# A change to a kernel

A Trainium2 kernel in Tile. Each change is traced through the code before it is run; then its result is given, and at the end why.

## The inputs

From the reference program:

~~~python
D_MODEL = 2048
BATCH = 1
SEQ = 256
DEPTH = 1
HEAD_DIM = 128
N_ATTN_HEADS = 8
ATTN_WIDTH = N_ATTN_HEADS * HEAD_DIM
N_CONV_GROUPS = 8
CONV_CH = N_CONV_GROUPS * HEAD_DIM
MIX_WIDTH = ATTN_WIDTH + CONV_CH
IN_COLS = 3 * ATTN_WIDTH + 2 * CONV_CH
CONV_K = 31
MOBA_BLOCK = 256
MOBA_TOPK = 3
Q_CHUNK = 128
D_FF = -(-8 * D_MODEL // (3 * 256)) * 256
N_MOD = 6
RMS_EPS = 1e-6
LN_EPS = 1e-5
NEG_INF = -1e30
kernel_name = 'hybrid_conv_moba_block'
_drawn_inputs = setup_inputs
def setup_inputs(seed: int = 0) -> dict:
    key = jax.random.key(seed)
    ks = jax.random.split(key, 18)
    def nrm(k, shape, s):
        return jax.random.normal(k, shape, jnp.float32) * s
    L, D = DEPTH, D_MODEL
    return {
        'x': nrm(ks[0], (BATCH, SEQ, D), 1.0),
        'c': nrm(ks[1], (BATCH, D), 1.0),
        'ada_w': nrm(ks[2], (L, D, N_MOD * D), 0.5 * D ** -0.5),
        'ada_b': nrm(ks[3], (L, N_MOD * D), 0.02),
        'mix_pre_g': 1.0 + nrm(ks[4], (L, D), 0.02),
        'mix_post_g': 1.0 + nrm(ks[5], (L, D), 0.02),
        'w_in': nrm(ks[6], (L, D, IN_COLS), D ** -0.5),
        'conv_w': nrm(ks[7], (L, CONV_K, CONV_CH), CONV_K ** -0.5),
        'conv_b': nrm(ks[8], (L, CONV_CH), 0.02),
        'conv_ln_g': 1.0 + nrm(ks[9], (L, CONV_CH), 0.02),
        'conv_ln_b': nrm(ks[10], (L, CONV_CH), 0.02),
        'w_out': nrm(ks[11], (L, MIX_WIDTH, D), MIX_WIDTH ** -0.5),
        'ffn_pre_g': 1.0 + nrm(ks[12], (L, D), 0.02),
        'ffn_post_g': 1.0 + nrm(ks[13], (L, D), 0.02),
        'w_gate': nrm(ks[14], (L, D, D_FF), D ** -0.5),
        'w_up': nrm(ks[15], (L, D, D_FF), D ** -0.5),
        'w_down': nrm(ks[16], (L, D_FF, D), D_FF ** -0.5),
    }
def setup_inputs(seed=0):
    import zlib
    import numpy as np
    out = dict(_drawn_inputs(seed))
    spreads = {}
    factors = {'mix_pre_g': 8.0,
     'mix_post_g': 8.0,
     'conv_b': 21.736,
     'conv_ln_g': 35.452,
     'conv_ln_b': 36.734,
     'ffn_pre_g': 22.328,
     'ffn_post_g': 32.511}
    for name, (base, spread) in spreads.items():
        noise = np.random.default_rng([zlib.crc32(name.encode()), seed]).standard_normal(out[name].shape)
        drawn = base * np.exp(spread * noise) if base else spread * noise
        out[name] = __import__('jax').numpy.asarray(drawn.astype(out[name].dtype))
    for name, factor in factors.items():
        out[name] = (out[name] * factor).astype(out[name].dtype)
    return out
~~~

## The kernel

This version passes the check below. Parts that the changes do not touch are left out, as marked.

~~~python
import heapq
from collections import deque
from contextlib import ExitStack
import concourse.bass as bass
import concourse.tile as tile
from concourse import mybir
from concourse._compat import with_exitstack
from concourse.masks import make_causal_mask, make_identity
F32 = mybir.dt.float32
F32R = mybir.dt.float32r
AF = mybir.ActivationFunctionType
ALU = mybir.AluOpType
AX = mybir.AxisListType
P = 128
D = 2048
NT = 2
KB = 16
NH = 8
AW = 1024
CCH = 1024
CT = 8
TAPS = 31
DFF = 5632
HALO = TAPS - 1
RMS_EPS = 1e-6
LN_EPS = 1e-5
SCALE = 128.0 ** -0.5
NEG = -1e30
SH1, SC1, G1, SH2, SC2, G2 = range(6)
CFG = {
    "raw": 4, "wh": 5, "wl": 4, "t2": 4, "heads": 2, "acc": 2,
    "nw": 2,
    "nact": 0,
    "mode": {SC1: "pppp", SH1: "pppp", G1: "pppp", SC2: "pppp", SH2: "pppp", G2: "dddd"},
    "qkv": ((0, 0, 4), (0, 4, 8), (0, 8, 12), (0, 12, 16)),
    "parts": ((0, 1, 2, 3), (4, 5, 6, 7), (8, 9, 10)),
    "g1_from": 0, "c_from": 0, "g2_from": 8,
}
class Slots:
    def __init__(self, tiles):
        self.free = deque(tiles)
class Buf:
    def __init__(self, pool):
        self.pool, self.t, self.left = pool, None, 0
class Task:
    __slots__ = ("eng", "cost", "prio", "emit", "bufs", "lag", "wait", "succ", "seq", "done")
class Plan:
    HOP = 0.12
    def __init__(self):
        self.tasks = []
        self.wq, self.aq = deque(), deque()
    def add(self, eng, cost, prio, emit, deps=(), bufs=(), lag=0.0):
        t = Task()
        t.eng, t.cost, t.prio, t.emit, t.bufs, t.lag = eng, cost, prio, emit, list(bufs), lag
        t.wait, t.succ, t.seq, t.done = 0, [], len(self.tasks), False
        for d in set(x for x in deps if x is not None):
            d.succ.append(t)
            t.wait += 1
        for b in t.bufs:
            b.left += 1
        self.tasks.append(t)
        return t
    @staticmethod
    def can(t):
        need = {}
        for b in t.bufs:
            if b.t is None:
                need[b.pool] = need.get(b.pool, 0) + 1
        return all(len(p.free) >= n for p, n in need.items())
    def order(self, nw):
        out, events, ready = [], [], {}
        busy = {}
        n = [0]
        state = {"w_out": 0}
        def push(at, kind, t):
            n[0] += 1
            heapq.heappush(events, (at, n[0], kind, t))
        def arm(t, at):
            push(at, "ready", t)
        def start(t, now):
            for b in t.bufs:
                if b.t is None:
                    b.t = b.pool.free.popleft()
            out.append(t)
            busy[t.eng] = True
            push(now + t.cost, "free", t)
            push(now + t.cost + t.lag, "done", t)
        def pick_dma(now):
            w = self.wq[0] if self.wq else None
            a = self.aq[0] if self.aq else None
            a_ok = a is not None and a["t"].wait == 0 and self.can(a["t"])
            w_ok = w is not None and self.can(w["t"])
            ahead = sum(1 for x in state.setdefault("open", []) if not x.done)
# ... lines 94 to 109 left out
        for t in self.tasks:
            ready.setdefault(t.eng, [])
            if t.wait == 0 and t.eng != "DMA":
                arm(t, 0.0)
        now = 0.0
        left = len(self.tasks)
        while True:
            for eng, q in ready.items():
# ... lines 118 to 131 left out
                for h in held:
                    heapq.heappush(q, h)
            if not events:
                break
            now = events[0][0]
            while events and events[0][0] <= now + 1e-9:
                _, _, kind, t = heapq.heappop(events)
                if kind == "ready":
                    heapq.heappush(ready[t.eng], (t.prio, t.seq, t))
                elif kind == "free":
                    busy[t.eng] = False
                else:
                    t.done = True
                    left -= 1
                    for b in t.bufs:
                        b.left -= 1
                        if b.left == 0:
                            b.pool.free.append(b.t)
                    for s in t.succ:
                        s.wait -= 1
                        if s.wait == 0 and s.eng != "DMA":
                            arm(s, now + (0.02 if s.eng == t.eng else self.HOP))
        self.span = now
        if left:
            for e, q in ready.items():
                print(e, [(round(p_, 3), t.emit.__qualname__, [b.t is not None for b in t.bufs]) for p_, _, t in sorted(q)[:4]])
        assert left == 0, "the plan stops with %d tasks left" % left
        return out
class Job:
    def __init__(self, pool, stat, kdeps, evac):
        self.stat, self.kdeps, self.evac = stat, kdeps, evac
        self.ps = [Buf(pool) for _ in range(NT)]
        self.n = 0
@with_exitstack
def block_kernel(ctx, tc, x, c, ada_w, ada_b, mix_pre_g, mix_post_g, w_in, conv_w, conv_b,
                 ln_g, ln_b, w_out, ffn_pre_g, ffn_post_g, w_gate, w_up, w_down, out):
    nc = tc.nc
    ada_w, w_in, w_out, w_gate, w_up, w_down = (w[0] for w in (ada_w, w_in, w_out, w_gate, w_up, w_down))
    x, out, conv_w = x[0], out[0], conv_w[0]
    sb = ctx.enter_context(tc.tile_pool(name="sb", bufs=1))
    pp = ctx.enter_context(tc.tile_pool(name="pp", bufs=1, space=bass.MemoryType.PSUM))
    ctx.enter_context(tc.manual_schedule())
    def sbt(shape, name, dt=F32):
        return sb.tile(shape, dt, name=name)
    raw_pool = Slots([sbt([P, 4, 512], "raw%d" % i) for i in range(CFG["raw"])])
    wh_pool = Slots([sbt([P, 2, 512], "wh%d" % i, F32R) for i in range(CFG["wh"])])
    wl_pool = Slots([sbt([P, 2, 512], "wl%d" % i, F32R) for i in range(CFG["wl"])])
    t2_pool = Slots([sbt([P, 512], "t2_%d" % i) for i in range(CFG["t2"])])
    hd_pool = Slots([sbt([P, 512], "hd%d" % i) for i in range(CFG["heads"])])
    ac_pool = Slots([sbt([P, 512], "ac%d" % i) for i in range(CFG["acc"])])
    br_pool = Slots([sbt([1, 512], "brow")])
    pa_pool = Slots([pp.tile([P, 512], F32, name="pa%d" % i) for i in range(4)])
    pt_pool = Slots([pp.tile([P, 512], F32, name="pt%d" % i) for i in range(4)])
    shapes = {
        "hT": ("A", [P, 2, KB, 256], F32R), "y1": ("A", [P, NT, D], F32), "h2": ("A", [P, 2, KB, 256], F32R),
        "ag": ("AG", [P, NT, 2 * CCH], F32), "prod": ("AG", [P, 2, CT, 256], F32),
        "mixc": ("AG", [P, 2, CT, 256], F32R), "hid0": ("AG", [P, KB, 256], F32R),
        "xt": ("X", [P, NT, D], F32), "mixa": ("X", [P, 2, NH, 256], F32R), "hid1": ("X", [P, KB, 256], F32R),
        "qkv": ("Q", [P, NT, 3 * AW], F32), "y2": ("Q", [P, NT, D], F32),
        "conv": ("CV", [P, CT * (256 + HALO) + CT * 256], F32), "x1": ("CV", [P, NT, D], F32),
    }
    made = {}
    def T(name):
        if name not in made:
            tag, shape, dt = shapes[name]
            made[name] = sb.tile(shape, dt, tag="slot" + tag, name=name)
        return made[name]
# ... lines 199 to 203 left out
    def f32(ap):
        return ap.bitcast(F32)
    def wsrc(w, row, col):
        return w[row:row + 512, col:col + 512].rearrange("(k p) n -> p k n", p=P)
    setf = gain
    rows = setf[:, 0:128]
    r = 0
    col_of = {}
    for name, src, n in (("c", c, 16), ("mpg", mix_pre_g, 16), ("fpg", ffn_pre_g, 16),
                         ("cb", conv_b, 8), ("lg", ln_g, 8), ("lb", ln_b, 8)):
        (nc.sync if name == "c" else nc.gpsimd).dma_start(rows[r:r + n, :], src.rearrange("o (a b) -> (o a) b", b=P))
        col_of[name] = (r, r + n)
        r += n
# ... lines 217 to 219 left out
    ident = sbt([P, P], "ident")
# ... lines 221 to 237 left out
    stats = sbt([P, 64], "stats")
    s1, b1, s2, b2 = (sbt([P, KB], n) for n in ("s1", "b1", "s2", "b2"))
# ... lines 240 to 251 left out
    def gcol(name, i, n=1):
        a = col_of[name][0] + i
        return cols[:, a:a + n]
    plan = Plan()
    add = plan.add
    def act(o, i, f=AF.Copy, **kw):
        return lambda: nc.scalar.activation(get(o), get(i), f, **kw)
    def get(a):
        return a() if callable(a) else a
    def rsqrt_task(dst, src, deps, prio, parts=None):
        if parts is not None:
            deps = [add("DVE", 0.1, prio, lambda: nc.vector.reduce_sum(dst, parts, axis=AX.X), deps)]
            src = dst
        def f():
            nc.gpsimd.tensor_scalar(dst, src, 1.0 / D, RMS_EPS, op0=ALU.mult, op1=ALU.add)
            nc.gpsimd.tensor_tensor(dst, dst, mhalf[:, 0:1], op=ALU.pow)
        return add("POOL", 0.5, prio, f, deps)
    r1, rs1 = [], []
    for t in range(NT):
        def ld(t=t):
            nc.scalar.dma_start(T("xt")[:, t, :], x[P * t:P * t + P, :])
# ... lines 273 to 276 left out
        r1.append(q)
    def ada(m, q, before, after=0, prio=0.5, deps0=()):
        mode = CFG["mode"][m][q]
        acc = Buf(ac_pool)
        ps = Buf(pt_pool) if mode == "p" else None
        prev = None
        for kq in range(4):
            raw = Buf(raw_pool)
            load = add("DMA", 2.92, 0, lambda kq=kq, raw=raw: nc.sync.dma_start(raw.t, wsrc(ada_w, 512 * kq, m * D + 512 * q)), bufs=[raw], lag=2.0)
            plan.aq.append({"t": load, "before": before, "after": after})
            if mode == "p":
                def f(kq=kq, raw=raw):
                    for k in range(4):
                        nc.tensor.matmul(ps.t[32 * k:32 * k + 32, :], cpad[:, 4 * kq + k, :], raw.t[:, k, :],
                                         start=kq == 0, stop=kq == 3, tile_position=(0, 32 * k), skip_group_check=True)
                prev = add("PE", 1.03, prio, f, [load, prev], [raw, ps])
            else:
                def f(kq=kq, raw=raw):
                    for k in range(4):
                        s = cact[:, 4 * kq + k:4 * kq + k + 1]
                        if kq == 0 and k == 0:
                            nc.vector.tensor_scalar(acc.t, raw.t[:, k, :], s, None, op0=ALU.mult)
                        else:
                            nc.vector.scalar_tensor_tensor(acc.t, raw.t[:, k, :], s, acc.t, op0=ALU.mult, op1=ALU.add)
                prev = add("DVE", 2.4, prio, f, [load, prev], [raw, acc])
        if mode == "p":
            prev = add("ACT", 0.55, prio, lambda: nc.scalar.activation(acc.t, ps.t, AF.Copy), [prev], [ps, acc])
        pt = Buf(pt_pool)
        if m in (G1, G2):
            br = Buf(br_pool)
            a = add("POOL", 1.1, prio, lambda: nc.gpsimd.dma_start(br.t, ada_b[:, m * D + 512 * q:m * D + 512 * q + 512]), [prev], [br], lag=2.5)
            a = add("DVE", 0.6, prio, lambda: nc.vector.tensor_add(acc.t[0:1, :], acc.t[0:1, :], br.t), [a], [br, acc])
            a = add("PE", 0.86, prio, lambda: nc.tensor.matmul(pt.t, ones, acc.t, start=True, stop=True), [a], [pt, acc])
            g = gain[:, 512 * q:512 * q + 512]
            return add("DVE", 0.63, prio, lambda: nc.vector.tensor_mul(g, g, pt.t), [a] + list(deps0), [pt])
        def sums():
            for j in range(4):
                nc.tensor.matmul(pt.t[:, j:j + 1], acc.t[:, P * j:P * j + P], ones[:, 0:1], start=True, stop=True)
        a = add("PE", 0.42, prio, sums, [prev], [pt, acc])
        def fin():
            bias = adab[:, 16 * m + 4 * q:16 * m + 4 * q + 4]
            if m in (SH1, SH2):
                dst = b1 if m == SH1 else b2
                nc.vector.tensor_add(dst[:, 4 * q:4 * q + 4], pt.t[:, 0:4], bias)
            else:
                dst, g = (s1, "mpg") if m == SC1 else (s2, "fpg")
                d = dst[:, 4 * q:4 * q + 4]
                nc.vector.tensor_add(d, pt.t[:, 0:4], bias)
                nc.vector.scalar_tensor_tensor(d, d, 1.0, gcol(g, 4 * q, 4), op0=ALU.add, op1=ALU.mult)
        return add("DVE", 0.25, prio, fin, [a], [pt])
    def h_chunk(q, src, dst, rs, rdeps, s, b, sdeps, prio, before):
        xn = []
        for t in range(NT):
            z = Buf(t2_pool)
            a = add("ACT", 0.55, prio, lambda t=t, z=z: nc.scalar.activation(z.t, T(src)[:, t, 512 * q:512 * q + 512], AF.Copy, scale=rs[t]), rdeps + before, [z])
            xn.append((z, a))
        outs = []
        for half in range(2):
            pt, hf = Buf(pt_pool), Buf(t2_pool)
            kb = 4 * q + 2 * half
            def turn(pt=pt, half=half):
                for k in range(2):
                    for t in range(NT):
                        nc.tensor.transpose(pt.t[:, 256 * k + P * t:256 * k + P * t + P],
                                            xn[t][0].t[:, P * (2 * half + k):P * (2 * half + k) + P], ident)
            a = add("PE", 0.45, prio, turn, [xn[0][1], xn[1][1]], [pt, xn[0][0], xn[1][0]])
            def scale(pt=pt, hf=hf, kb=kb):
                for k in range(2):
                    sl = slice(256 * k, 256 * k + 256)
                    nc.vector.tensor_scalar(hf.t[:, sl], pt.t[:, sl], s[:, kb + k:kb + k + 1], b[:, kb + k:kb + k + 1], op0=ALU.mult, op1=ALU.add)
            def high(pt=pt, kb=kb):
                for k in range(2):
                    nc.scalar.activation(T(dst)[:, 0, kb + k, :], pt.t[:, 256 * k:256 * k + 256], AF.Identity,
                                         bias=b[:, kb + k:kb + k + 1], scale=s[:, kb + k:kb + k + 1])
            e1 = add("ACT", 0.8, prio, high, [a] + sdeps, [pt])
            e2 = add("DVE", 0.9, prio, scale, [a] + sdeps, [pt, hf])
            e3 = add("DVE", 0.6, prio, lambda hf=hf, kb=kb: nc.vector.tensor_sub(
                T(dst)[:, 1, kb:kb + 2, :], hf.t.rearrange("p (k n) -> p k n", k=2), f32(T(dst)[:, 0, kb:kb + 2, :])), [e1, e2], [hf])
            outs.append([e1, e3])
        return outs
    last_mm = [None]
    nw = [0]
    def weights(w, row0, col, kbs, job):
        for i in range(0, len(kbs), 4):
            raw = Buf(raw_pool)
            load = add("DMA", 2.92, 0, lambda raw=raw, i=i: nc.sync.dma_start(raw.t, wsrc(w, row0 + P * kbs[i], col)), bufs=[raw], lag=2.0)
            for u in range(2):
                wh, wl = Buf(wh_pool), Buf(wl_pool)
                p = 1.0 + 1e-4 * nw[0]
                a = add("ACT", 0.95, p, lambda raw=raw, u=u, wh=wh: nc.scalar.activation(wh.t, raw.t[:, 2 * u:2 * u + 2, :], AF.Copy), [load], [raw, wh])
                b = add("DVE", 1.135, p, lambda raw=raw, u=u, wh=wh, wl=wl: nc.vector.tensor_sub(wl.t, raw.t[:, 2 * u:2 * u + 2, :], f32(wh.t)), [a], [raw, wh, wl])
                ks = kbs[i + 2 * u:i + 2 * u + 2]
                fin = i + 4 >= len(kbs) and u == 1
                first = job.n == 0
                job.n += 1
                def mm(ks=ks, wh=wh, wl=wl, first=first, fin=fin):
                    for j, kb in enumerate(ks):
                        for t in range(NT):
                            hi, lo = job.stat(kb, t)
                            st, en = first and j == 0, fin and j == 1
                            nc.tensor.matmul(job.ps[t].t, hi, wh.t[:, j, :], start=st, stop=False)
                            nc.tensor.matmul(job.ps[t].t, hi, wl.t[:, j, :], start=False, stop=False)
                            nc.tensor.matmul(job.ps[t].t, lo, wh.t[:, j, :], start=False, stop=en)
                deps = [b, last_mm[0]]
                for kb in ks:
                    deps += job.kdeps(kb)
                last_mm[0] = add("PE", 2.6, 3.0, mm, deps, [wh, wl] + job.ps)
            plan.wq.append({"t": load, "i": nw[0], "end": b})
            nw[0] += 1
        if job.evac is not None:
            return job.evac(job, last_mm[0])
    H1 = {}
    def stat(name):
        return lambda kb, t: (T(name)[:, 0, kb, P * t:P * t + P], T(name)[:, 1, kb, P * t:P * t + P])
    h_stat, h2_stat = stat("hT"), stat("h2")
    def h1_deps(kb):
        return H1[kb // 4][(kb % 4) // 2]
    def put(dst, job, last, first, prio=0.0):
        ts = []
        for t in range(NT):
            if first:
                ts.append(add("ACT", 0.55, prio, lambda t=t: nc.scalar.activation(dst(t), job.ps[t].t, AF.Copy), [last], [job.ps[t]]))
            else:
                ts.append(add("DVE", 0.63, prio, lambda t=t: nc.vector.tensor_add(dst(t), dst(t), job.ps[t].t), [last], [job.ps[t]]))
        return ts
    AGD = {}
    U = {}
    def ag_evac(q, kind, j):
        def f(job, last):
            AGD[kind, j] = put(lambda t: T("ag")[:, t, CCH * kind + 512 * j:CCH * kind + 512 * j + 512], job, last, q == 0)
            if q == 3 and kind == 1:
                glu(j)
        return f
    def glu(j):
        us = []
        for t in range(NT):
            def part(kind, t=t):
                return T("ag")[:, t, CCH * kind + 512 * j:CCH * kind + 512 * j + 512]
            e = add("ACT", 0.55, 0.3, lambda part=part: nc.scalar.activation(part(1), part(1), AF.Sigmoid), [AGD[1, j][t]])
            us.append(add("DVE", 0.6, 0.3, lambda part=part: nc.vector.tensor_mul(part(0), part(0), part(1)), [e, AGD[0, j][t]]))
        for pair in range(2):
            pt = Buf(pt_pool)
            ct = 4 * j + 2 * pair
            def turn(pt=pt, ct=ct):
                for k in range(2):
                    for t in range(NT):
                        nc.tensor.transpose(pt.t[:, 256 * k + P * t:256 * k + P * t + P], T("ag")[:, t, P * (ct + k):P * (ct + k) + P], ident)
            a = add("PE", 0.45, 0.3, turn, us, [pt])
            U[ct] = U[ct + 1] = add("ACT", 0.55, 0.3, lambda pt=pt, ct=ct: nc.scalar.activation(
                upad[:, ct:ct + 2, HALO:], pt.t.rearrange("p (k n) -> p k n", k=2), AF.Copy), [a], [pt])
    def conv():
        nv = CT - CFG["nact"]
        prev = {}
        for g0 in (0, 4):
# ... lines 431 to 434 left out
                def f(i=i, g0=g0, g1=g1):
                    for k in range(g0, g1):
                        w = taps[:, k, i:i + 1]
                        if i == 0:
                            nc.vector.tensor_scalar(cacc[:, k, :], upad[:, k, 0:256], w, gcol("cb", k), op0=ALU.mult, op1=ALU.add)
                        else:
                            nc.vector.scalar_tensor_tensor(cacc[:, k, :], upad[:, k, i:i + 256], w, cacc[:, k, :], op0=ALU.mult, op1=ALU.add)
# ... lines 442 to 448 left out
                def sc(i=i):
                    for k in range(nv, CT):
                        w = taps[:, k, i:i + 1]
                        if i == 0:
                            nc.scalar.activation(cacc[:, k, :], upad[:, k, 0:256], AF.Identity, bias=gcol("cb", k), scale=w)
                        else:
                            nc.scalar.activation(T("prod")[:, i % 2, k, :], upad[:, k, i:i + 256], AF.Copy, scale=w)
                a = add("ACT", 0.4 * CFG["nact"], 5.0 + 0.001 * i, sc, us + [pv[i % 2]])
                if i:
                    pa = add("DVE", 0.28 * CFG["nact"] + 0.07, 5.0 + 0.001 * i, lambda i=i: nc.vector.tensor_add(
                        cacc[:, nv:], cacc[:, nv:], T("prod")[:, i % 2, nv:]), [a, pa])
# ... lines 460 to 464 left out
    def wide(ap, n):
        return ap.unsqueeze(1).to_broadcast([P, n, 256])
    MIXC = {}
    def layer_norm(cdone):
        pr_ = 0.4
        pairs = [slice(2 * i, 2 * i + 2) for i in range(CT // 2)]
        pm = Buf(pt_pool)
        def mean():
            for t in range(CT):
                nc.tensor.matmul(pm.t[:, 0:256], lnavg, cacc[:, t, :], start=t == 0, stop=t == CT - 1)
# ... lines 475 to 477 left out
            b = add("DVE", 0.63, pr_, lambda pr=pr: nc.vector.tensor_sub(cacc[:, pr], cacc[:, pr], wide(pm.t[:, 0:256], 2)), [a], [pm])
# ... lines 479 to 481 left out
        def var():
            for k in range(CT):
                for t in range(NT):
                    nc.tensor.matmul(pv[t].t[:, 0:1], lnt[:, k, P * t:P * t + P], lnavg[:, 0:1], start=k == 0, stop=k == CT - 1)
        a = add("PE", 1.0, pr_, var, sq, pv)
        def veps():
            for t in range(NT):
                nc.vector.tensor_scalar(v[:, t:t + 1], pv[t].t[:, 0:1], LN_EPS, None, op0=ALU.add)
# ... lines 490 to 492 left out
        def spread():
            for t in range(NT):
                nc.tensor.matmul(pb.t[:, P * t:P * t + P], v[:, t:t + 1].to_broadcast([P, P]), ident, start=True, stop=True)
# ... lines 496 to 498 left out
            m = add("DVE", 0.63, pr_, lambda pr=pr: nc.vector.tensor_mul(cacc[:, pr], cacc[:, pr], wide(pb.t[:, 0:256], 2)), [b], [pb])
            def silu(pr=pr):
                for t in range(pr.start, pr.stop):
                    nc.scalar.activation(lnt[:, t, :], cacc[:, t, :], AF.Silu, bias=gcol("lb", t), scale=gcol("lg", t))
            s = add("ACT", 1.0, pr_, silu, [m, a])
            h = add("DVE", 0.35, pr_, lambda pr=pr: nc.vector.tensor_copy(T("mixc")[:, 0, pr], lnt[:, pr]), [s])
            l = add("DVE", 0.6, pr_, lambda pr=pr: nc.vector.tensor_sub(T("mixc")[:, 1, pr], lnt[:, pr], f32(T("mixc")[:, 0, pr])), [h])
# ... lines 506 to 508 left out
    QKV = {}
    MIXA = {}
    def qkv_evac(kind, j, first, fin):
        def f(job, last):
            QKV[kind, j] = put(lambda t: T("qkv")[:, t, AW * kind + 512 * j:AW * kind + 512 * j + 512], job, last, first)
            if fin and kind == 2:
                for h in range(4):
                    attention(4 * j + h)
        return f
    def attention(h):
        pr_ = 0.6 + 0.01 * h
# ... lines 520 to 523 left out
        pt = [Buf(pt_pool) for _ in range(4)]
        def qk():
            for kind in range(2):
                for t in range(NT):
                    nc.tensor.transpose(pt[0].t[:, 256 * kind + P * t:256 * kind + P * t + P], T("qkv")[:, t, AW * kind + o:AW * kind + o + P], ident)
        a = add("PE", 0.45, pr_, qk, QKV[0, j] + QKV[1, j], [pt[0], z])
        a = add("ACT", 0.55, pr_, lambda: nc.scalar.activation(z.t, pt[0].t, AF.Copy), [a], [pt[0], z])
        def score():
            nc.tensor.matmul(pt[1].t[:, 0:128], z.t[:, 0:128], z.t[:, 256:384], start=True, stop=True)
            nc.tensor.matmul(pt[1].t[:, 128:384], z.t[:, 128:256], z.t[:, 256:512], start=True, stop=True)
        a = add("PE", 0.66, pr_, score, [a], [pt[1], z])
        def stat():
            p = pt[1].t
            for s in (0, 256):
                nc.vector.tensor_add(p[:, s:s + P], p[:, s:s + P], mask)
            nc.vector.reduce_max(mx[:, 0:1], p[:, 0:128], axis=AX.X)
            nc.vector.reduce_max(mx[:, 1:2], p[:, 128:384], axis=AX.X)
            nc.vector.tensor_scalar(mx[:, 0:2], mx[:, 0:2], -SCALE, None, op0=ALU.mult)
        b = add("DVE", 1.4, pr_, stat, [a], [pt[1]])
        def exp():
            nc.scalar.activation(z.t[:, 0:128], pt[1].t[:, 0:128], AF.Exp, bias=mx[:, 0:1], scale=SCALE, accum_out=mx[:, 2:3])
            nc.scalar.activation(z.t[:, 128:384], pt[1].t[:, 128:384], AF.Exp, bias=mx[:, 1:2], scale=SCALE, accum_out=mx[:, 3:4])
        b = add("ACT", 0.8, pr_, exp, [b], [pt[1], z])
        b = add("DVE", 0.1, pr_, lambda: nc.vector.reciprocal(mx[:, 2:4], mx[:, 2:4]), [b])
        def norm():
            nc.scalar.activation(z.t[:, 0:128], z.t[:, 0:128], AF.Copy, scale=mx[:, 2:3])
            nc.scalar.activation(z.t[:, 128:384], z.t[:, 128:384], AF.Copy, scale=mx[:, 3:4])
        b = add("ACT", 0.7, pr_, norm, [b], [z])
        def turn():
            for i in range(3):
                nc.tensor.transpose(pt[2].t[:, P * i:P * i + P], z.t[:, P * i:P * i + P], ident)
        b = add("PE", 0.35, pr_, turn, [b], [z, pt[2]])
        b = add("ACT", 0.45, pr_, lambda: nc.scalar.activation(z.t[:, 0:384], pt[2].t[:, 0:384], AF.Copy), [b], [z, pt[2]])
        def pv():
            v = [T("qkv")[:, t, 2 * AW + o:2 * AW + o + P] for t in range(NT)]
            p = pt[3].t
            nc.tensor.matmul(p[:, 0:128], v[0], z.t[:, 0:128], start=True, stop=True)
            nc.tensor.matmul(p[:, 128:256], v[0], z.t[:, 128:256], start=True, stop=False)
            nc.tensor.matmul(p[:, 128:256], v[1], z.t[:, 256:384], start=False, stop=True)
        b = add("PE", 0.66, pr_, pv, [b] + QKV[2, j], [z, pt[3]])
        h1 = add("ACT", 0.33, pr_, lambda: nc.scalar.activation(T("mixa")[:, 0, h, :], pt[3].t[:, 0:256], AF.Copy), [b], [pt[3]])
        h2 = add("DVE", 0.35, pr_, lambda: nc.vector.tensor_sub(T("mixa")[:, 1, h, :], pt[3].t[:, 0:256], f32(T("mixa")[:, 0, h, :])), [h1], [pt[3]])
        MIXA[h] = [h1, h2]
    def mix_stat(kb, t):
        m = T("mixa") if kb < NH else T("mixc")
        return m[:, 0, kb % NH, P * t:P * t + P], m[:, 1, kb % NH, P * t:P * t + P]
    def mix_deps(kb):
        return MIXA[kb] if kb < NH else MIXC[kb - NH]
    YD = {}
    def y_evac(y, part, cg, fin, base, gdep):
        def f(job, last):
            def d(t):
                return T(y)[:, t, 512 * cg:512 * cg + 512]
            put_ = put(d, job, last, part == 0)
            if not fin:
                return
            for t in range(NT):
                o = base + 4 * t + cg
                a = add("ACT", 0.55, 0.1, lambda t=t, o=o: nc.scalar.activation(job.ps[t].t, d(t), AF.Square, accum_out=stats[:, o:o + 1]), [put_[t]], [job.ps[t]])
                b = add("DVE", 0.6, 0.15, lambda t=t: nc.vector.tensor_mul(d(t), d(t), gain[:, 512 * cg:512 * cg + 512]), [a, gdep[cg]])
                YD[t, cg] = (a, b)
        return f
    def hid_stat(kb, t):
        return T("hid0")[:, kb, P * t:P * t + P], T("hid1")[:, kb, P * t:P * t + P]
    HID = {}
    GATE = {}
    def gate_evac(g):
        def f(job, last):
            GATE[g] = []
            for t in range(NT):
                z = Buf(t2_pool)
                a = add("ACT", 0.55, 0.0, lambda t=t, z=z: nc.scalar.activation(z.t, job.ps[t].t, AF.Silu), [last], [job.ps[t], z])
                GATE[g].append((z, a))
        return f
    def up_evac(g, slot):
        def f(job, last):
            HID[slot] = []
            for t in range(NT):
                z, ga = GATE[g][t]
                a = add("DVE", 0.63, 0.0, lambda t=t, z=z: nc.vector.tensor_mul(z.t, z.t, job.ps[t].t), [last, ga], [job.ps[t], z])
                pt = Buf(pt_pool)
                def turn(z=z, pt=pt):
                    for k in range(4):
                        nc.tensor.transpose(pt.t[:, P * k:P * k + P], z.t[:, P * k:P * k + P], ident)
                a = add("PE", 0.45, 0.3, turn, [a], [z, pt])
                def part(s, t=t):
                    return T("hid%d" % s)[:, 4 * slot:4 * slot + 4, P * t:P * t + P]
                h = add("ACT", 0.55, 0.2, lambda pt=pt, part=part: nc.scalar.activation(part(0), pt.t.rearrange("p (k n) -> p k n", k=4), AF.Copy), [a], [pt])
                l = add("DVE", 0.63, 0.2, lambda pt=pt, part=part: nc.vector.tensor_sub(part(1), pt.t.rearrange("p (k n) -> p k n", k=4), f32(part(0))), [h], [pt])
                HID[slot] += [h, l]
        return f
    for q in range(4):
        sd = [ada(SC1, q, nw[0]), ada(SH1, q, nw[0])]
        H1[q] = h_chunk(q, "xt", "hT", r1, rs1, s1, b1, sd, 0.5, sum(H1[q - 1], []) if q else [])
        ks = list(range(4 * q, 4 * q + 4))
        for j in range(2):
            for kind in range(2):
                weights(w_in, 0, 3 * AW + CCH * kind + 512 * j, ks, Job(pa_pool, h_stat, h1_deps, ag_evac(q, kind, j)))
        for j, k0, k1 in CFG["qkv"]:
            if k1 == 4 * q + 4:
                for kind in range(3):
                    weights(w_in, 0, AW * kind + 512 * j, list(range(k0, k1)),
                            Job(pa_pool, h_stat, h1_deps, qkv_evac(kind, j, k0 == 0, k1 == KB)))
    cdone = conv()
    lends = layer_norm(cdone)
    def load_gain(src, deps):
        return add("POOL", 1.1, 0.6, lambda: nc.gpsimd.dma_start(gain, bass.AP(tensor=src.tensor, offset=src.offset, ap=[[0, P], [1, D]])), deps, lag=6.0)
    x1l = [add("POOL", 1.1, 0.5, lambda t=t: nc.gpsimd.dma_start(T("x1")[:, t, :], x[P * t:P * t + P, :]), lends, lag=6.0) for t in range(NT)]
    js = sorted(set(range(2)) - set(j for j, _, k1 in CFG["qkv"] if k1 == KB))
    for j in js:
        for kind in range(3):
            weights(w_in, 0, AW * kind + 512 * j, list(range(KB)), Job(pa_pool, h_stat, h1_deps, qkv_evac(kind, j, True, True)))
    n1 = nw[0]
    nout = 16
    gl = load_gain(mix_post_g, [])
    G1D = [ada(G1, q, n1 + 8, CFG["g1_from"], 1.5, [gl]) for q in range(4)]
    S2D = [[ada(SC2, q, n1 + nout, CFG["c_from"], 1.6), ada(SH2, q, n1 + nout, CFG["c_from"], 1.6)] for q in range(4)]
    for ks, part in ((range(0, 4), 0), (range(4, 8), 1), (range(8, 16), 2)):
        for cg in range(4):
            weights(w_out, 0, 512 * cg, list(ks), Job(pa_pool, mix_stat, mix_deps, y_evac("y1", part, cg, part == 2, 40, G1D)))
    r2, rs2 = [], []
    for t in range(NT):
        q, q2 = stats[:, 4 + t:5 + t], stats[:, 6 + t:7 + t]
        rr = rsqrt_task(q, None, [YD[t, cg][0] for cg in range(4)], 0.1, stats[:, 40 + 4 * t:44 + 4 * t])
        sqs = []
        for i in range(4):
            sl = slice(512 * i, 512 * i + 512)
            a = add("DVE", 0.6, 0.1, lambda t=t, sl=sl, q=q: nc.vector.scalar_tensor_tensor(T("x1")[:, t, sl], T("y1")[:, t, sl], q, T("x1")[:, t, sl], op0=ALU.mult, op1=ALU.add), [rr, YD[t, i][1]] + x1l)
            o = 48 + 4 * t + i
            sqs.append(add("ACT", 0.55, 0.1, lambda t=t, sl=sl, o=o: nc.scalar.activation(T("y1")[:, t, sl], T("x1")[:, t, sl], AF.Square, accum_out=stats[:, o:o + 1]), [a]))
        rs2.append(rsqrt_task(q2, None, sqs, 0.1, stats[:, 48 + 4 * t:52 + 4 * t]))
        r2.append(q2)
    H2 = {}
    for q in range(4):
        H2[q] = h_chunk(q, "x1", "h2", r2, rs2, s2, b2, S2D[q], 0.2 + 0.01 * q, sum(H2[q - 1], []) if q else [])
    def h2_deps(kb):
        return H2[kb // 4][(kb % 4) // 2]
    gl = load_gain(ffn_post_g, [YD[k][1] for k in list(YD)])
    G2D = [ada(G2, q, 10 ** 6, nw[0] + CFG["g2_from"], 6.0, [gl]) for q in range(4)]
    YD.clear()
    for p, gs in enumerate(CFG["parts"]):
        for slot, g in enumerate(gs):
            weights(w_gate, 0, 512 * g, list(range(KB)), Job(pa_pool, h2_stat, h2_deps, gate_evac(g)))
            weights(w_up, 0, 512 * g, list(range(KB)), Job(pa_pool, h2_stat, h2_deps, up_evac(g, slot)))
        for cg in range(4):
            weights(w_down, 512 * gs[0], 512 * cg, list(range(4 * len(gs))),
                    Job(pa_pool, hid_stat, lambda kb: HID[kb // 4], y_evac("y2", p, cg, p == len(CFG["parts"]) - 1, 48, G2D)))
    for t in range(NT):
        q = stats[:, 56 + t:57 + t]
        rr = rsqrt_task(q, None, [YD[t, cg][0] for cg in range(4)], 0.1, stats[:, 48 + 4 * t:52 + 4 * t])
        for i in range(4):
            sl = slice(512 * i, 512 * i + 512)
            def fin(t=t, sl=sl, q=q):
                nc.vector.scalar_tensor_tensor(T("x1")[:, t, sl], T("y2")[:, t, sl], q, T("x1")[:, t, sl], op0=ALU.mult, op1=ALU.add)
                nc.sync.dma_start(out[P * t:P * t + P, sl], T("x1")[:, t, sl])
            add("DVE", 0.6, 0.1, fin, [rr, YD[t, i][1]])
    for t in plan.order(CFG["nw"]):
        t.emit()
    CFG["span"] = plan.span
_INS = ['x', 'c', 'ada_w', 'ada_b', 'mix_pre_g', 'mix_post_g', 'w_in', 'conv_w', 'conv_b', 'conv_ln_g',
        'conv_ln_b', 'w_out', 'ffn_pre_g', 'ffn_post_g', 'w_gate', 'w_up', 'w_down']
_OUTS = [((1, 256, 2048), 'float32')]
def kernel(**inputs):
# ... lines 687 to 690 left out
    from concourse.bass_utils import run_bass_kernel_spmd as _run
    nc = _bacc.Bacc("TRN2", target_bir_lowering=False, num_devices=1)
    arrays, args = {}, []
    for name in _INS:
        a = _np.ascontiguousarray(inputs[name])
        arrays[f"in_{name}_dram"] = a
        args.append(nc.dram_tensor(f"in_{name}_dram", a.shape, _mybir.dt.from_np(a.dtype), kind="ExternalInput").ap())
    for i, (shape, dtype) in enumerate(_OUTS):
        dt = _mybir.dt.from_np(_np.dtype(dtype))
        args.append(nc.dram_tensor(f"out_{i}_dram", shape, dt, kind="ExternalOutput").ap())
    with _tile.TileContext(nc) as tc:
        block_kernel(tc, *args)
    r = _run(nc, [arrays], core_ids=[0])
    got = tuple(r.results[0][f"out_{i}_dram"] for i in range(len(_OUTS)))
    return got[0]
~~~

## The check

Each version is built for the chip and then run in the instruction-level simulator with its race detector on. The run must end, and the outputs must be finite and agree with the reference within bounds. A version can fail by a data race, a semaphore race, a deadlock, NaN or inf, wrong values, a read of memory that it has not written, or a refusal by the build. The simulator fills memory that was never written with NaN and refuses most reads of bytes that still belong to an earlier tile. Tile gives a tile its slot at its first write; tiles of one tag take their slots in the order in which the code first writes them, while other ready work may be reordered; a deadlock over slots is found when the kernel is built.

## Change 1, to the kernel above

~~~diff
--- before.py
+++ after.py
@@ -30,7 +30,7 @@
 CFG = {
     "raw": 4, "wh": 5, "wl": 4, "t2": 4, "heads": 2, "acc": 2,
     "nw": 2,
-    "nact": 0,
+    "nact": 0, "stagger": 4,
     "mode": {SC1: "pppp", SH1: "pppp", G1: "pppp", SC2: "pppp", SH2: "pppp", G2: "dddd"},
     "qkv": ((0, 0, 4), (0, 4, 8), (0, 8, 12), (0, 12, 16)),
     "parts": ((0, 1, 2, 3), (4, 5, 6, 7), (8, 9, 10)),
@@ -161,7 +161,6 @@
     def __init__(self, pool, stat, kdeps, evac):
         self.stat, self.kdeps, self.evac = stat, kdeps, evac
         self.ps = [Buf(pool) for _ in range(NT)]
-        self.n = 0
 @with_exitstack
 def block_kernel(ctx, tc, x, c, ada_w, ada_b, mix_pre_g, mix_post_g, w_in, conv_w, conv_b,
                  ln_g, ln_b, w_out, ffn_pre_g, ffn_post_g, w_gate, w_up, w_down, out):
@@ -354,9 +353,9 @@
                 T(dst)[:, 1, kb:kb + 2, :], hf.t.rearrange("p (k n) -> p k n", k=2), f32(T(dst)[:, 0, kb:kb + 2, :])), [e1, e2], [hf])
             outs.append([e1, e3])
         return outs
-    last_mm = [None]
     nw = [0]
-    def weights(w, row0, col, kbs, job):
+    def weights(w, row0, col, kbs, job, stagger=0):
+        units = []
         for i in range(0, len(kbs), 4):
             raw = Buf(raw_pool)
             load = add("DMA", 2.92, 0, lambda raw=raw, i=i: nc.sync.dma_start(raw.t, wsrc(w, row0 + P * kbs[i], col)), bufs=[raw], lag=2.0)
@@ -365,39 +364,39 @@
                 p = 1.0 + 1e-4 * nw[0]
                 a = add("ACT", 0.95, p, lambda raw=raw, u=u, wh=wh: nc.scalar.activation(wh.t, raw.t[:, 2 * u:2 * u + 2, :], AF.Copy), [load], [raw, wh])
                 b = add("DVE", 1.135, p, lambda raw=raw, u=u, wh=wh, wl=wl: nc.vector.tensor_sub(wl.t, raw.t[:, 2 * u:2 * u + 2, :], f32(wh.t)), [a], [raw, wh, wl])
-                ks = kbs[i + 2 * u:i + 2 * u + 2]
-                fin = i + 4 >= len(kbs) and u == 1
-                first = job.n == 0
-                job.n += 1
-                def mm(ks=ks, wh=wh, wl=wl, first=first, fin=fin):
-                    for j, kb in enumerate(ks):
-                        for t in range(NT):
-                            hi, lo = job.stat(kb, t)
-                            st, en = first and j == 0, fin and j == 1
-                            nc.tensor.matmul(job.ps[t].t, hi, wh.t[:, j, :], start=st, stop=False)
-                            nc.tensor.matmul(job.ps[t].t, hi, wl.t[:, j, :], start=False, stop=False)
-                            nc.tensor.matmul(job.ps[t].t, lo, wh.t[:, j, :], start=False, stop=en)
-                deps = [b, last_mm[0]]
-                for kb in ks:
-                    deps += job.kdeps(kb)
-                last_mm[0] = add("PE", 2.6, 3.0, mm, deps, [wh, wl] + job.ps)
+                units.append((kbs[i + 2 * u:i + 2 * u + 2], wh, wl, b))
             plan.wq.append({"t": load, "i": nw[0], "end": b})
             nw[0] += 1
-        if job.evac is not None:
-            return job.evac(job, last_mm[0])
+        n = len(units)
+        order = [(u, t) for u in range(n - stagger) for t in range(NT)]
+        order += [(u, t) for t in range(NT) for u in range(n - stagger, n)]
+        last = [None] * NT
+        for u, t in order:
+            ks, wh, wl, b = units[u]
+            def mm(u=u, t=t, ks=ks, wh=wh, wl=wl):
+                for j, kb in enumerate(ks):
+                    hi, lo = job.stat(kb, t)
+                    nc.tensor.matmul(job.ps[t].t, hi, wh.t[:, j, :], start=u == 0 and j == 0, stop=False)
+                    nc.tensor.matmul(job.ps[t].t, hi, wl.t[:, j, :], start=False, stop=False)
+                    nc.tensor.matmul(job.ps[t].t, lo, wh.t[:, j, :], start=False, stop=u == n - 1 and j == 1)
+            deps = [b, last[t]]
+            for kb in ks:
+                deps += job.kdeps(kb, t)
+            last[t] = add("PE", 1.3, 3.0, mm, deps, [wh, wl, job.ps[t]])
+        job.evac(job, last)
     H1 = {}
     def stat(name):
         return lambda kb, t: (T(name)[:, 0, kb, P * t:P * t + P], T(name)[:, 1, kb, P * t:P * t + P])
     h_stat, h2_stat = stat("hT"), stat("h2")
-    def h1_deps(kb):
+    def h1_deps(kb, t):
         return H1[kb // 4][(kb % 4) // 2]
     def put(dst, job, last, first, prio=0.0):
         ts = []
         for t in range(NT):
             if first:
-                ts.append(add("ACT", 0.55, prio, lambda t=t: nc.scalar.activation(dst(t), job.ps[t].t, AF.Copy), [last], [job.ps[t]]))
+                ts.append(add("ACT", 0.55, prio, lambda t=t: nc.scalar.activation(dst(t), job.ps[t].t, AF.Copy), [last[t]], [job.ps[t]]))
             else:
-                ts.append(add("DVE", 0.63, prio, lambda t=t: nc.vector.tensor_add(dst(t), dst(t), job.ps[t].t), [last], [job.ps[t]]))
+                ts.append(add("DVE", 0.63, prio, lambda t=t: nc.vector.tensor_add(dst(t), dst(t), job.ps[t].t), [last[t]], [job.ps[t]]))
         return ts
     AGD = {}
     U = {}
@@ -567,7 +566,7 @@
     def mix_stat(kb, t):
         m = T("mixa") if kb < NH else T("mixc")
         return m[:, 0, kb % NH, P * t:P * t + P], m[:, 1, kb % NH, P * t:P * t + P]
-    def mix_deps(kb):
+    def mix_deps(kb, t):
         return MIXA[kb] if kb < NH else MIXC[kb - NH]
     YD = {}
     def y_evac(y, part, cg, fin, base, gdep):
@@ -592,15 +591,15 @@
             GATE[g] = []
             for t in range(NT):
                 z = Buf(t2_pool)
-                a = add("ACT", 0.55, 0.0, lambda t=t, z=z: nc.scalar.activation(z.t, job.ps[t].t, AF.Silu), [last], [job.ps[t], z])
+                a = add("ACT", 0.55, 0.0, lambda t=t, z=z: nc.scalar.activation(z.t, job.ps[t].t, AF.Silu), [last[t]], [job.ps[t], z])
                 GATE[g].append((z, a))
         return f
     def up_evac(g, slot):
         def f(job, last):
-            HID[slot] = []
+            HID[slot] = [None] * NT
             for t in range(NT):
                 z, ga = GATE[g][t]
-                a = add("DVE", 0.63, 0.0, lambda t=t, z=z: nc.vector.tensor_mul(z.t, z.t, job.ps[t].t), [last, ga], [job.ps[t], z])
+                a = add("DVE", 0.63, 0.0, lambda t=t, z=z: nc.vector.tensor_mul(z.t, z.t, job.ps[t].t), [last[t], ga], [job.ps[t], z])
                 pt = Buf(pt_pool)
                 def turn(z=z, pt=pt):
                     for k in range(4):
@@ -610,7 +609,7 @@
                     return T("hid%d" % s)[:, 4 * slot:4 * slot + 4, P * t:P * t + P]
                 h = add("ACT", 0.55, 0.2, lambda pt=pt, part=part: nc.scalar.activation(part(0), pt.t.rearrange("p (k n) -> p k n", k=4), AF.Copy), [a], [pt])
                 l = add("DVE", 0.63, 0.2, lambda pt=pt, part=part: nc.vector.tensor_sub(part(1), pt.t.rearrange("p (k n) -> p k n", k=4), f32(part(0))), [h], [pt])
-                HID[slot] += [h, l]
+                HID[slot][t] = [h, l]
         return f
     for q in range(4):
         sd = [ada(SC1, q, nw[0]), ada(SH1, q, nw[0])]
@@ -640,24 +639,47 @@
     S2D = [[ada(SC2, q, n1 + nout, CFG["c_from"], 1.6), ada(SH2, q, n1 + nout, CFG["c_from"], 1.6)] for q in range(4)]
     for ks, part in ((range(0, 4), 0), (range(4, 8), 1), (range(8, 16), 2)):
         for cg in range(4):
-            weights(w_out, 0, 512 * cg, list(ks), Job(pa_pool, mix_stat, mix_deps, y_evac("y1", part, cg, part == 2, 40, G1D)))
+            weights(w_out, 0, 512 * cg, list(ks), Job(pa_pool, mix_stat, mix_deps, y_evac("y1", part, cg, part == 2, 40, G1D)),
+                    CFG["stagger"] if part == 2 and cg == 3 else 0)
     r2, rs2 = [], []
     for t in range(NT):
         q, q2 = stats[:, 4 + t:5 + t], stats[:, 6 + t:7 + t]
-        rr = rsqrt_task(q, None, [YD[t, cg][0] for cg in range(4)], 0.1, stats[:, 40 + 4 * t:44 + 4 * t])
+        pr_ = 0.1 + 0.01 * t
+        rr = rsqrt_task(q, None, [YD[t, cg][0] for cg in range(4)], pr_, stats[:, 40 + 4 * t:44 + 4 * t])
         sqs = []
         for i in range(4):
             sl = slice(512 * i, 512 * i + 512)
-            a = add("DVE", 0.6, 0.1, lambda t=t, sl=sl, q=q: nc.vector.scalar_tensor_tensor(T("x1")[:, t, sl], T("y1")[:, t, sl], q, T("x1")[:, t, sl], op0=ALU.mult, op1=ALU.add), [rr, YD[t, i][1]] + x1l)
+            a = add("DVE", 0.66, pr_, lambda t=t, sl=sl, q=q: nc.vector.scalar_tensor_tensor(T("x1")[:, t, sl], T("y1")[:, t, sl], q, T("x1")[:, t, sl], op0=ALU.mult, op1=ALU.add), [rr, YD[t, i][1]] + x1l)
             o = 48 + 4 * t + i
-            sqs.append(add("ACT", 0.55, 0.1, lambda t=t, sl=sl, o=o: nc.scalar.activation(T("y1")[:, t, sl], T("x1")[:, t, sl], AF.Square, accum_out=stats[:, o:o + 1]), [a]))
-        rs2.append(rsqrt_task(q2, None, sqs, 0.1, stats[:, 48 + 4 * t:52 + 4 * t]))
+            sqs.append(add("ACT", 0.61, pr_, lambda t=t, sl=sl, o=o: nc.scalar.activation(T("y1")[:, t, sl], T("x1")[:, t, sl], AF.Square, accum_out=stats[:, o:o + 1]), [a]))
+        rs2.append(rsqrt_task(q2, None, sqs, pr_, stats[:, 48 + 4 * t:52 + 4 * t]))
         r2.append(q2)
     H2 = {}
+    def h2_chunk(q, t, prio, before):
+        z, pt, hf = Buf(t2_pool), Buf(pt_pool), Buf(t2_pool)
+        a = add("ACT", 0.6, prio, lambda: nc.scalar.activation(z.t, T("x1")[:, t, 512 * q:512 * q + 512], AF.Copy, scale=r2[t]), [rs2[t]] + before, [z])
+        def turn():
+            for k in range(4):
+                nc.tensor.transpose(pt.t[:, P * k:P * k + P], z.t[:, P * k:P * k + P], ident)
+        a = add("PE", 0.45, prio, turn, [a], [z, pt])
+        ks = [(k, slice(P * k, P * k + P), s2[:, 4 * q + k:4 * q + k + 1], b2[:, 4 * q + k:4 * q + k + 1]) for k in range(4)]
+        def high():
+            for k, sl, s, b in ks:
+                nc.scalar.activation(T("h2")[:, 0, 4 * q + k, P * t:P * t + P], pt.t[:, sl], AF.Identity, bias=b, scale=s)
+        def scale():
+            for k, sl, s, b in ks:
+                nc.vector.tensor_scalar(hf.t[:, sl], pt.t[:, sl], s, b, op0=ALU.mult, op1=ALU.add)
+        def low():
+            o = T("h2")[:, 0:2, 4 * q:4 * q + 4, P * t:P * t + P]
+            nc.vector.tensor_sub(o[:, 1], hf.t.rearrange("p (k n) -> p k n", k=4), f32(o[:, 0]))
+        e1 = add("ACT", 1.4, prio, high, [a] + S2D[q], [pt])
+        e2 = add("DVE", 1.3, prio, scale, [a] + S2D[q], [pt, hf])
+        e3 = add("DVE", 0.6, prio, low, [e1, e2], [hf])
+        return [e1, e3]
     for q in range(4):
-        H2[q] = h_chunk(q, "x1", "h2", r2, rs2, s2, b2, S2D[q], 0.2 + 0.01 * q, sum(H2[q - 1], []) if q else [])
-    def h2_deps(kb):
-        return H2[kb // 4][(kb % 4) // 2]
+        H2[q] = [h2_chunk(q, t, 0.2 + 0.01 * q + 0.001 * t, H2[q - 1][t] if q else []) for t in range(NT)]
+    def h2_deps(kb, t):
+        return H2[kb // 4][t]
     gl = load_gain(ffn_post_g, [YD[k][1] for k in list(YD)])
     G2D = [ada(G2, q, 10 ** 6, nw[0] + CFG["g2_from"], 6.0, [gl]) for q in range(4)]
     YD.clear()
@@ -667,7 +689,8 @@
             weights(w_up, 0, 512 * g, list(range(KB)), Job(pa_pool, h2_stat, h2_deps, up_evac(g, slot)))
         for cg in range(4):
             weights(w_down, 512 * gs[0], 512 * cg, list(range(4 * len(gs))),
-                    Job(pa_pool, hid_stat, lambda kb: HID[kb // 4], y_evac("y2", p, cg, p == len(CFG["parts"]) - 1, 48, G2D)))
+                    Job(pa_pool, hid_stat, lambda kb, t: HID[kb // 4][t], y_evac("y2", p, cg, p == len(CFG["parts"]) - 1, 48, G2D)),
+                    CFG["stagger"] if p == len(CFG["parts"]) - 1 and cg == 3 else 0)
     for t in range(NT):
         q = stats[:, 56 + t:57 + t]
         rr = rsqrt_task(q, None, [YD[t, cg][0] for cg in range(4)], 0.1, stats[:, 48 + 4 * t:52 + 4 * t])
~~~

### Trace

1. Hunks in order.
- `CFG`: `"stagger": 4` is added.
- `Job`: `self.n` goes.
- `weights`: units are collected, then one PE task is made per (unit, t) with bufs `[wh, wl, job.ps[t]]`. The kernel-wide chain `last_mm` becomes a per-job, per-t chain `last[t]`. `start` and `stop` come from `u`.
- `h1_deps`, `mix_deps`, `hid_stat` lambda, `h2_deps`: take `t`. `put`, `gate_evac`, `up_evac`: use `last[t]`; `HID[slot]` becomes a list over t.
- w_out and w_down: the last job gets `stagger`.
- Residual loop: priority `0.1 + 0.01 * t`, new costs.
- `h2_chunk` replaces `h_chunk` for h2: one chunk per (q, t), touching `t2_pool`, `pt_pool`, `x1` (tag slotCV) and `h2` (tag slotA).

2. Accumulation flags. Is each bank started once? For a w_in job with 4 kbs, n = 2 and stagger 0: order (0,0),(0,1),(1,0),(1,1). `start=u == 0 and j == 0` fires once per t, on the first of twelve matmuls; `stop=u == n - 1 and j == 1` fires on the last. `last[t]` keeps u order within a bank. Two t's use two tiles, hence two banks, so one `first_mm` clear, which the Trainium skill's PSUM page says covers a whole 2 KiB bank over the written quadrants, does not reach the other. Closed.

3. Stagger counts. w_out part 2: kbs 8..15, n = 4, `range(0)` is empty, order t0 u0..u3, then t1 u0..u3. All four wl slots may be held until t1 runs; wl is 4 and wh is 5. A t1 task needs only its unit's `b`, its own `last[1]` and a pa bank, so it can release them. w_down last part: 3 groups, 12 kbs, n = 6, two plain units and four staggered. It fits four wl slots too.

4. Loss of `last_mm`. Could later jobs starve an earlier one of a pa bank? All these PE tasks have priority 3.0 and ties go to lower `seq`; units reach PE through weights converted in load order. There are four pa banks and two per job. The part of `order` that handles held tasks is partly left out. Nothing visible shows a circular hold: an evacuation of t needs only `last[t]`. Could y1 (tag slotA) be first written while hT is still read? Part 0 of w_out needs MIXA 0..3, and the last w_in jobs have lower `seq` and earlier weights, so they go first on PE. No fault found there.

5. `gate_evac`/`up_evac` with t2. t0 can lead t1 by at most four units because wl slots are freed only after both t's. A gate z for t0 can occupy one t2 slot while t1's chunks still need two; three remain, and z and hf of a chunk are taken and returned in sequence. pt: with `before` chaining q to q-1, at most two h2 chunks hold pt banks, leaving two for `ada`. No cycle.

6. `h2_chunk` values. `turn` puts kb 4q+k in columns 128k of pt; `high` writes `T("h2")[:, 0, 4q+k, 128t..]` with s2/b2 column 4q+k; `low` subtracts the high half from hf, output [P,4,128] against hf viewed as [P,4,128]. `h2_stat` reads the same indices, and `h2_deps(kb, t)` returns `H2[kb // 4][t]`. The arithmetic is right, and the engines (ACT and DVE reading PSUM, writing SBUF) are legal.

7. Tag slotA. `shapes` gives "y1" and "h2" both tag "A", and pool `sb` has `bufs=1`. So the first write of h2 needs y1 to be finished with. Who still uses y1? The residual loop: `scalar_tensor_tensor(T("x1")[:, t, sl], T("y1")[:, t, sl], ...)` reads it, and `activation(T("y1")[:, t, sl], T("x1")[:, t, sl], AF.Square, ...)` writes it as scratch, for t = 0 and t = 1.
Before, `h_chunk` had `rs` = both entries of rs2 in `rdeps`, so every Square into y1 preceded the first h2 write. Now the first task of `h2_chunk` has `[rs2[t]] + before`. For q = 0, t = 0 that is `[rs2[0]]` alone; `high` adds `[a] + S2D[q]`. No edge leads from t = 1's y1 accesses to `high` of t = 0.

8. Does the plan nevertheless place them the safe way round? Priorities favour t = 1 (0.11 against 0.2), but only if its tasks are ready. With stagger 4 on the last w_out job, the t1 run of four PE tasks at 1.3 ends up to about 5.2 after t0's. PE cost per load is 5.2 against 2.92 of DMA, so PE is the bound and the t0 tasks, lower in `seq`, tend to go first.
Count from t0's last matmul, with hops 0.12: put 0.63, Square 0.55, reduce 0.1, POOL 0.5, four DVE steps 2.64, last Square 0.61, reduce 0.1, POOL 0.5, scale copy 0.6, transpose 0.45; with about ten hops, `high` of (0, 0) can begin near 8.
For t1 the last Square into y1 ends after the same chain to that point, about 5.5, shifted by 5.2: near 10.7. S2D is loaded well before, under `n1 + nout`. So `high(0, 0)` is emitted before at least the last t = 1 accesses of y1. This overlap is the purpose of the stagger, so the order is the expected one rather than a rare one.

9. Consequence. Emission follows `plan.order` under `tc.manual_schedule()`. The h2 tile wants the single slotA at `high(0, 0)` on ACT; y1's release depends on all of its accessors, including ACT Squares emitted later in ACT's queue. `tc.manual_schedule()` fixes ACT's order as emitted, so a `high` waiting on that release stands in front of the very Squares that would permit it. That is a cycle over a slot, found at build.

10. Remaining places. `x1` shares slotCV with conv and is loaded after `lends`, unchanged. `hid0`/`hid1` follow mixc/mixa: the first up evacuation lies many wl turns after the last w_out unit. `stats` columns 40 to 57 are unchanged in use. These add no fault.

11. Forecast. One fault stands out: h2 and y1 share one slot, and per-t dependencies let h2's first write precede y1's last uses for t = 1. The expected symptom is a slot deadlock at build. A lesser possibility is refusal of a read of bytes owned by another tile, or a plan whose left-out pieces shift timings enough to hide the overlap.

Verdict before the run: it deadlocks (chance of passing: 10 in 100).

### Result

The version deadlocked.

~~~text
DeadlockException: Deadlock detected!
Tile h2_3084 (needed by I-3085, InstActivation from kernel.py::668) is waiting for a slot of tag 'slotA' of pool 'sb' (bufs=1); all of that tag's slots are held by y1_2350.
If the tiles on a line above must be live at the same time, raise bufs= for their tag or give some of them another tag.
  line 724, in kernel: with _tile.TileContext(nc) as tc:
~~~

## Trying a fix

Steps 7 to 9 found it: h2_3084, first written by I-3085, waits for slotA (bufs=1), which y1_2350 keeps for t = 1. The live halves need separate slots. Splitting slotA into two of 16 KiB supplies them without gating t = 0 on t = 1.

~~~diff
--- before.py
+++ after.py
@@ -183,5 +183,6 @@
     pt_pool = Slots([pp.tile([P, 512], F32, name="pt%d" % i) for i in range(4)])
     shapes = {
-        "hT": ("A", [P, 2, KB, 256], F32R), "y1": ("A", [P, NT, D], F32), "h2": ("A", [P, 2, KB, 256], F32R),
+        "hT0": ("A", [P, KB, 256], F32R), "y1": ("A", [P, NT, D], F32), "h21": ("A", [P, 2, KB, P], F32R),
+        "hT1": ("B", [P, KB, 256], F32R), "h20": ("B", [P, 2, KB, P], F32R),
         "ag": ("AG", [P, NT, 2 * CCH], F32), "prod": ("AG", [P, 2, CT, 256], F32),
         "mixc": ("AG", [P, 2, CT, 256], F32R), "hid0": ("AG", [P, KB, 256], F32R),
@@ -346,10 +347,10 @@
             def high(pt=pt, kb=kb):
                 for k in range(2):
-                    nc.scalar.activation(T(dst)[:, 0, kb + k, :], pt.t[:, 256 * k:256 * k + 256], AF.Identity,
+                    nc.scalar.activation(T(dst + "0")[:, kb + k, :], pt.t[:, 256 * k:256 * k + 256], AF.Identity,
                                          bias=b[:, kb + k:kb + k + 1], scale=s[:, kb + k:kb + k + 1])
             e1 = add("ACT", 0.8, prio, high, [a] + sdeps, [pt])
             e2 = add("DVE", 0.9, prio, scale, [a] + sdeps, [pt, hf])
             e3 = add("DVE", 0.6, prio, lambda hf=hf, kb=kb: nc.vector.tensor_sub(
-                T(dst)[:, 1, kb:kb + 2, :], hf.t.rearrange("p (k n) -> p k n", k=2), f32(T(dst)[:, 0, kb:kb + 2, :])), [e1, e2], [hf])
+                T(dst + "1")[:, kb:kb + 2, :], hf.t.rearrange("p (k n) -> p k n", k=2), f32(T(dst + "0")[:, kb:kb + 2, :])), [e1, e2], [hf])
             outs.append([e1, e3])
         return outs
@@ -386,7 +387,8 @@
         job.evac(job, last)
     H1 = {}
-    def stat(name):
-        return lambda kb, t: (T(name)[:, 0, kb, P * t:P * t + P], T(name)[:, 1, kb, P * t:P * t + P])
-    h_stat, h2_stat = stat("hT"), stat("h2")
+    def h_stat(kb, t):
+        return T("hT0")[:, kb, P * t:P * t + P], T("hT1")[:, kb, P * t:P * t + P]
+    def h2_stat(kb, t):
+        return T("h2%d" % t)[:, 0, kb, :], T("h2%d" % t)[:, 1, kb, :]
     def h1_deps(kb, t):
         return H1[kb // 4][(kb % 4) // 2]
@@ -658,5 +660,5 @@
     def h2_chunk(q, t, prio, before):
         z, pt, hf = Buf(t2_pool), Buf(pt_pool), Buf(t2_pool)
-        a = add("ACT", 0.6, prio, lambda: nc.scalar.activation(z.t, T("x1")[:, t, 512 * q:512 * q + 512], AF.Copy, scale=r2[t]), [rs2[t]] + before, [z])
+        a = add("ACT", 0.6, prio, lambda: nc.scalar.activation(z.t, T("x1")[:, t, 512 * q:512 * q + 512], AF.Copy, scale=r2[t]), rs2[:t + 1] + before, [z])
         def turn():
             for k in range(4):
@@ -666,10 +668,10 @@
         def high():
             for k, sl, s, b in ks:
-                nc.scalar.activation(T("h2")[:, 0, 4 * q + k, P * t:P * t + P], pt.t[:, sl], AF.Identity, bias=b, scale=s)
+                nc.scalar.activation(T("h2%d" % t)[:, 0, 4 * q + k, :], pt.t[:, sl], AF.Identity, bias=b, scale=s)
         def scale():
             for k, sl, s, b in ks:
                 nc.vector.tensor_scalar(hf.t[:, sl], pt.t[:, sl], s, b, op0=ALU.mult, op1=ALU.add)
         def low():
-            o = T("h2")[:, 0:2, 4 * q:4 * q + 4, P * t:P * t + P]
+            o = T("h2%d" % t)[:, 0:2, 4 * q:4 * q + 4, :]
             nc.vector.tensor_sub(o[:, 1], hf.t.rearrange("p (k n) -> p k n", k=4), f32(o[:, 0]))
         e1 = add("ACT", 1.4, prio, high, [a] + S2D[q], [pt])
~~~

`h20` follows only `hT1`, whose reads end before the last w_out parts; `h21` follows y1, and `rs2[:t + 1]` puts both residual rows before it. Each tile is 16 KiB per partition, so the total stays 32 KiB. A left-out line that names `hT` would break. The other risk is a second slot order, such as hid0 behind mixc, that the first deadlock hid; held wl slots argue against it. Chance of passing: 83 in 100.

The patched version passed the check.

The pass bears out separate slots as the cure: `h20` can be written while `y1` is in use. "which y1_2350 keeps for t = 1" is the trace's reading, since the message names no t. `rs2[:t + 1]` makes t = 1 wait for t = 0 because `y1` stayed one tile; no run tested that hunk alone. The overlap of t = 0 with t = 1 stays. The patched version was not run on a chip.

## Why change 1 failed

The rule that decides the case, from the check's text and `bufs=1`: a new tile of a one-slot tag can be written only after every access of the old one. Before the change, the whole `rs2` in `rdeps` put both t's Squares into `T("y1")` ahead of the first h2 write.

On a chip. The build stops while the instructions are being ordered, so no program exists and nothing reaches a chip.

The trace in hindsight. The forecast was right, and steps 7 to 9 decided it.

Step 7 misnames an argument: "`rs` = both entries of rs2 in `rdeps`". The call passes `r2` as `rs` and `rs2` as `rdeps`; its conclusion stands.

Step 4's "an evacuation of t needs only `last[t]`" holds for `put` alone: `gate_evac` also takes a t2 slot, and `up_evac` also waits for `ga`. Step 3's "needs only" likewise omits `job.kdeps(kb, t)`, which in w_out the t0 tasks have already waited for. Neither bears on the fault.

Step 8's "about 5.5" to t = 1's last Square recounts to 5.03 of cost plus six hops of 0.12, or 5.75, so "near 10.7" becomes 10.95. The path to `high` has eleven hops, 6.68 + 1.32 = 8.00, so the overlap holds.

Steps 4, 5 and 8 lean on `order`, partly left out. The first result settles that `high` was placed too early. The pass of the patched version agrees with the clearances in steps 4, 5 and 10: no second deadlock showed.

To carry over. When dependencies over a group are narrowed to one member each under `tc.manual_schedule()`, check every tile that shares a single-slot tag: each accessor of the old tile on the engine that first writes the new one, and the work on that engine that other accessors wait for, must still precede the first write of the new one. If it does not, restore that order, give the new tile another slot, or split the new tile along the members and give each part a slot that is free by the time its own member is ready.
